# A change to a kernel

A Trainium2 kernel in raw Bass for eight cores. Each change is traced through the code before it is run; then its result is given, and at the end why.

## The inputs

From the reference program:

~~~python
D_MODEL = 1024
BATCH = 1
SEQ = 1024
DEPTH = 1
N_POOL_GROUPS = 4
POOL_WINDOWS = (2, 4, 8, 16)
D_POOL = D_MODEL // 2
POOL_GROUP_DIM = D_POOL // N_POOL_GROUPS
HEAD_DIM = 64
D_ATTN = D_MODEL - D_POOL
N_HEADS = D_ATTN // HEAD_DIM
D_MIX = D_POOL + D_ATTN
D_IN = D_POOL + 3 * D_ATTN
D_FF = ((8 * D_MODEL // 3 + 255) // 256) * 256
CONV_WIDTH = 3
Q_BLOCK = 128
N_MOD = 6
EPS = 1e-6
kernel_name = "hybrid_pool_stickbreaking_convffn_adaln"
_drawn_inputs = setup_inputs
def setup_inputs(seed: int = 0) -> dict:
    key = jax.random.key(seed)
    ks = jax.random.split(key, 20)
    f32 = jnp.float32
    n = lambda k, shape, s: jax.random.normal(k, shape, f32) * s
    return {
        "x": n(ks[0], (BATCH, SEQ, D_MODEL), 1.0),
        "c": n(ks[1], (BATCH, D_MODEL), 1.0),
        "ada_w": n(ks[2], (DEPTH, D_MODEL, N_MOD * D_MODEL), 0.5 * D_MODEL ** -0.5),
        "ada_b": n(ks[3], (DEPTH, N_MOD * D_MODEL), 0.02),
        "norm1_g": 1.0 + n(ks[4], (DEPTH, D_MODEL), 0.05),
        "w_in": n(ks[5], (DEPTH, D_MODEL, D_IN), D_MODEL ** -0.5),
        "pool_w": n(ks[6], (DEPTH, N_POOL_GROUPS, POOL_GROUP_DIM, POOL_GROUP_DIM), POOL_GROUP_DIM ** -0.5),
        "pool_b": n(ks[7], (DEPTH, N_POOL_GROUPS, POOL_GROUP_DIM), 0.02),
        "pool_scale": 1.0 + n(ks[8], (DEPTH, D_POOL), 0.1),
        "q_norm_g": 1.0 + n(ks[9], (DEPTH, HEAD_DIM), 0.05),
        "k_norm_g": 1.0 + n(ks[10], (DEPTH, HEAD_DIM), 0.05),
        "attn_out_g": 1.0 + n(ks[11], (DEPTH, N_HEADS, HEAD_DIM), 0.05),
        "w_out": n(ks[12], (DEPTH, D_MIX, D_MODEL), D_MIX ** -0.5),
        "norm2_g": 1.0 + n(ks[13], (DEPTH, D_MODEL), 0.05),
        "w_up": n(ks[14], (DEPTH, D_MODEL, 2 * D_FF), D_MODEL ** -0.5),
        "conv_w": n(ks[15], (DEPTH, CONV_WIDTH, 2 * D_FF), CONV_WIDTH ** -0.5),
        "conv_b": n(ks[16], (DEPTH, 2 * D_FF), 0.02),
        "w_down": n(ks[17], (DEPTH, D_FF, D_MODEL), D_FF ** -0.5),
    }
def setup_inputs(seed=0):
    import zlib
    import numpy as np
    out = dict(_drawn_inputs(seed))
    spreads = {}
    factors = {'norm1_g': 3.821,
     'pool_b': 8.0,
     'pool_scale': 3.098,
     'q_norm_g': 8.0,
     'k_norm_g': 8.0,
     'attn_out_g': 5.294,
     'norm2_g': 3.852,
     'conv_b': 8.0}
    for name, (base, spread) in spreads.items():
        noise = np.random.default_rng([zlib.crc32(name.encode()), seed]).standard_normal(out[name].shape)
        drawn = base * np.exp(spread * noise) if base else spread * noise
        out[name] = __import__('jax').numpy.asarray(drawn.astype(out[name].dtype))
    for name, factor in factors.items():
        out[name] = (out[name] * factor).astype(out[name].dtype)
    return out
~~~

## The kernel

This version passes the check below. Parts that the changes do not touch are left out, as marked.

~~~python
from contextlib import ExitStack
import numpy as np
import concourse.bass as bass
from concourse import mybir
F32 = mybir.dt.float32
F32R = mybir.dt.float32r
BF16 = mybir.dt.bfloat16
ALU = mybir.AluOpType
ACT = mybir.ActivationFunctionType
AXIS = mybir.AxisListType
P = 128
CORES = 8
S = 1024
D = 1024
KT = D // P
DP = 512
GROUPS = 4
POOL_WINDOWS = (2, 4, 8, 16)
HEADS, HD = 8, 64
PAIRS = HEADS * HD // P
DFF = 2816
FT = DFF // P
NB = S // P
CONV_HALO = 2
HALO = 18
RUN = P // 2
HQ, SEG = RUN + CONV_HALO, RUN + HALO
Q, OWN = 2 * HQ, 2 * SEG
QOFF = HALO - CONV_HALO
EPS = 1e-6
MASKED = -1e30
CH = 1024
HALF = 512
STEPS = NB + 1
MIXED = (1, 2, 3)
FIRST_IN = 4
MASKED_STEPS = 6
UH = HEADS // 2
UC = UH * HQ
NU = 2
SCALE1, SHIFT1, GATE1, SHIFT2, SCALE2, GATE2 = range(6)
ADA_ORDER = (1, 0, 2, 3, 4, 5)
QUARTERS, GATE2_STEPS = 4, 3
KEYS_FIRST, VALUES_FIRST = (1, 2, 3, 4, 0), 3
EARLY = len(KEYS_FIRST)
X_ORDER = (1, 2, 0, 3, 4, 5, 6, 7)
X_NTH = {b: n + 1 for n, b in enumerate(X_ORDER)}
K_NTH = {b: n + 1 for n, b in enumerate(KEYS_FIRST + (5, 6, 7))}
KBUFS = 5
XBUFS = 5
X_HOME = {**{b: (b, XBUFS + b) for b in range(EARLY)}, 5: (0, 1), 6: (3, 2), 7: (4, XBUFS + 4)}
UNITS = (("k", 5), ("k", 6), ("k", 7), ("v", 5), ("v", 6), ("v", 7))
FILL = [(kind, b, k) for kind, b in UNITS for k in range(KT)]
FILL_TO = {1: (4, 8), 2: (11, 15), 3: (19, 22), 4: (26, 29), 5: (33, 36), 6: (40, 44), 7: (48, 48)}
POOL_IN = 1
DOWN_LAG = 2
SUMS_BEFORE = ((16, 17, 18), (19,))
SUMS_IN = tuple(tuple(range(a, b)) for a, b in ((20, 22), (22, 24), (24, 26), (26, 29), (29, 32), (32, 35), (35, 38), (38, 40), (40, 40)))
OUT_FIRST = 5
GATE2_IN = {6: 0, 9: 1, 12: 2, 15: 3}
FIRST = (("c", KT), ("ident", P))
HEAD = (("scale1_b", KT), ("n1", KT), ("q_g", 1), ("k_g", 1))
PAR = (("of_a", len(MIXED)), ("of_b", len(MIXED)), ("bias_a", len(MIXED)), ("bias_b", len(MIXED)), ("last_a", FIRST_IN),
       ("goes_on", FIRST_IN), ("valid", 1), ("ada_b", 5 * KT), ("n2", KT), ("pool_b", GROUPS), ("pool_s", GROUPS),
       ("out_g", PAIRS), ("conv_w", 3 * 2 * FT), ("conv_b", 2 * FT))
TAB = (("headavg", P), ("tri", P), ("keep", Q), ("invcnt", GROUPS * Q))
TAB2 = (("masks", MASKED_STEPS * HQ),)
def columns_of(fields):
    cols, end = {}, 0
    for name, n in fields:
        cols[name] = slice(end, end + n)
        end += n
    return cols, end
FIRST_COL, FIRST_END = columns_of(FIRST)
PAR_COL, PAR_END = columns_of(PAR)
HEAD_COL, HEAD_END = columns_of(HEAD)
TAB_COL, TAB_END = columns_of(TAB)
TAB2_COL, TAB2_END = columns_of(TAB2)
def weight_stream():
    s = [("ada", 0), ("x", 1), ("wk", 0), ("x", 2), ("ada", 1), ("x", 0), ("ada", 2), ("wk", 1), ("x", 3), ("ada", 3), ("x", 4),
         ("ada", 4), ("wk", 2), ("ada", 5), ("ada", 6), ("wk", 3), ("ada", 7), ("wv", 0), ("ada", 8), ("wv", 1), ("ada", 9),
         ("wv", 2), ("ada", 10), ("wv", 3), ("xr", 0), ("ada", 11), ("xr", 1), ("ada", 12), ("xr", 2), ("xr", 3), ("ada", 13),
         ("xr", 4), ("ada", 14), ("ada", 15)]
    s += [("q", j) for j in range(KT // 2)] + [("u", g) for g in range(GROUPS)]
    s += [("ada", n) for n in range(16, 21)] + [("x", 5), ("x", 6), ("xr", 5), ("xr", 6), ("ada", 21), ("x", 7)]
    s += [("ada", 22), ("ada", 23), ("ada", 24), ("xr", 7)]
    s += [("ada", n) for n in range(25, 5 * KT)] + [("out", m) for m in range(KT)]
    for f in range(FT):
        s += [("gate", f), ("val", f), ("down", f)]
        if f % 2 and f < 2 * QUARTERS:
            s += [("gate2", f - 1), ("gate2", f)]
    return s
STREAM = weight_stream()
ROWS_IN = ("x", "xr")
OWN_SLOT = {("xr", 5): 1, ("xr", 6): 0, ("xr", 7): 1, ("ada", 38): 0, ("ada", 39): 1}
RING0 = 5
RING1 = 16
def hybrid_layer(nc, w, cb, head, xb, xr, xo, first, par, tab, tab2, g2b, pw, out):
    with ExitStack() as ctx:
        base = (nc.sbuf_base + 31) // 32 * 32
        top = [base]
        def at(name, shape, dt, off):
            return nc.alloc_sbuf_tensor_at(name, shape, dt, offset=off)
        def take(nbytes):
            off = top[0]
            top[0] = (off + nbytes + 31) // 32 * 32
            assert top[0] <= 229368, top[0]
            return off
        def new(name, shape, dt=F32):
            n = 4 if dt != BF16 else 2
            for d in shape[1:]:
                n *= d
            return at(name, shape, dt, take(n))
# ... lines 114 to 134 left out
        v_rows = [x_buf(f"v_rows{b}", XBUFS + b % 4, [P, HALF], F32, HALF * 4 * (b // 4)) for b in range(NB)]
# ... lines 136 to 150 left out
        kT = [at(f"kT{j}", [P, HALF], F32, kT_at + HALF * 4 * j) for j in range(2)]
# ... lines 152 to 163 left out
        kT_first = at("kT_first", [P, HALF], F32, z_at + HEADS * HQ * 4 * 12)
        v_first = at("v_first", [P, HALF], F32, z_at + HEADS * HQ * 4 * 13)
# ... lines 166 to 184 left out
        ps = ctx.enter_context(nc.psum_tensor("ps", [P, 8, 512], F32))
        KP, VP, KTB, Z0, O0 = 0, 1, 2, 3, 6
        def c_(name, a=0, b=None):
            t, sl = ((head_sb, HEAD_COL[name]) if name in HEAD_COL else (par_sb, PAR_COL[name]) if name in PAR_COL else
                     (tab_sb, TAB_COL[name]) if name in TAB_COL else (first_sb, FIRST_COL[name]))
            return t[:, sl.start + a:(sl.stop if b is None else sl.start + b)]
        def bc(ap, shape, axis):
            return ap.unsqueeze(axis).broadcast_to(shape)
        ident, headavg, tri = c_("ident"), c_("headavg"), c_("tri")
        def sem(name):
            return ctx.enter_context(nc.semaphore(name))
# ... lines 196 to 218 left out
        s_k, s_v, s_kev, s_vev = sem("k_in_psum"), sem("v_in_psum"), sem("k_rows_ready"), sem("v_rows_ready")
        s_kraw, s_vraw = sem("k_raw_out_of_psum"), sem("v_raw_out_of_psum")
        s_ksq, s_ksum, s_krstd, s_kn = sem("k_squared"), sem("k_square_sums"), sem("k_rstd"), sem("k_normed")
        s_kturn, s_kT = sem("k_turned"), sem("kT_ready")
        s_qmixa, s_qmix = sem("mixed_queries_of_run_a"), sem("mixed_queries_ready")
        s_kfirst, s_vfirst = sem("first_block_keys_added"), sem("first_block_values_added")
# ... lines 225 to 243 left out
        W_SLOT = RING0 + RING1
# ... lines 245 to 266 left out
        def arrived(chunk):
            return s_ring[slot_of[chunk]], fill_of[chunk]
        def released(chunk):
            kind, n = chunk
            if kind == "gate2":
                return ((s_g2sum, GATE2_STEPS * (n // 2) + n % 2 + 1),)
            if kind == "q":
                return ((s_qk, 2 * n + 2),)
            return (({"xr": s_xsq, "ada": s_adasum, "down": s_wdlo, "out": s_proj, "gate": s_gate,
                      "val": s_val}[kind], n + 1),)
        def raw(chunk, k=None):
            t = ring[slot_of[chunk]]
            return t[:, :] if k is None else t[:, P * k:P * k + P]
        def half_of(kind, k):
            return raw((kind, k // 2))[:, HALF * (k % 2):HALF * (k % 2) + HALF]
        def flat(ap):
            return ap.rearrange("p a b -> p (a b)")
        def uc(g):
            return slice(UC * g, UC * g + UC)
        def zps(t, g):
            return ps[:, Z0 + (NU * t + g) % 3, 0:UC]
        def runs(ap):
            return ap.rearrange("p (r t) -> p r t", r=2)
        def own_rows(ap):
            return runs(ap)[:, :, CONV_HALO:]
        def taken(ap):
            return runs(ap)[:, :, QOFF:]
        def runs_of(t):
            return (0,) if t < MIXED[0] else (1,) if t > MIXED[-1] else (0, 1)
        def unit_ps(kind, b):
            return ps[:, (KP, VP)[UNITS.index((kind, b)) % 2], :]
        def k_ps(b):
            return ps[:, (Z0 + 2, VP, O0, O0 + 1, KP)[b], :] if b < EARLY else unit_ps("k", b)
        def v_ps(b):
            return ps[:, (VP, O0, O0 + 1, KP, VP)[b], :] if b < 5 else unit_ps("v", b)
        def proj_ps(m):
            return ps[:, KP + m // 3, Q * (m % 3):Q * (m % 3) + Q]
        def y_ps(g):
            return ps[:, VP if g < 3 else KP, Q * (g % 3):Q * (g % 3) + Q]
        def quarter(j):
            return slice(256 * j, 256 * j + 256)
        def residual(engine, j):
            cols = quarter(j)
            return engine.tensor_tensor(out_rows[:, cols], out_rows[:, cols], x2_rows[:, cols], ALU.add)
        def x_cols(b):
            return x_raw[b][:, :], flat(x_hi[b][:, :, :]), flat(x_lo[b][:, :, :])
        def up_ps(f, half):
            return ps[:, Z0 + f % 3 if half == 0 else (KTB, O0, O0 + 1)[f % 3], 0:Q]
        gate2_tile = {j: f for f, j in GATE2_IN.items()}
        def gate2_ps(f):
            return ps[:, (KTB, O0, O0 + 1)[f % 3], 256:512]
        block = ctx.enter_context(nc.Block())
        @block.sync
        def _(sp):
# ... lines 321 to 323 left out
            for chunk in STREAM:
# ... lines 325 to 334 left out
                if prev_in[chunk] is not None:
                    for done in released(prev_in[chunk]):
                        sp.wait_ge(*done)
                if chunk == ("xr", EARLY):
                    sp.wait_ge(s_shv, KT)
# ... lines 340 to 343 left out
                else:
                    src = w[n_w]
                    n_w += 1
                sp.dma_start(ring[j][:, :], src).then_inc(s_ring[j], 16)
                if chunk == ("wk", 3):
                    sp.dma_start(x_own[:, :, :], xo).then_inc(s_xo, 16)
# ... lines 350 to 369 left out
        def _(pool):
            g_ = nc.gpsimd
            g_.memset(ones[:, :], 1.0).then_inc(s_fill, 1)
            g_.memset(zeros_b[:, :], 0.0).then_inc(s_fill, 1)
            g_.memset(q_pad[:, :, :, :, :], 0.0).then_inc(s_fill, 1)
            steps = [0]
            def chained(ins):
                ins.then_inc(s_pool, 1)
                steps[0] += 1
                pool.wait_ge(s_pool, steps[0])
            def pooling():
                u, a, b = (w[:, :, :].rearrange("p g (r t) -> p g r t", r=2) for w in (u_cols, win_a, win_b))
                pool.wait_ge(s_ucols, 2)
                pool.wait_ge(s_loss, NU * 6)
                pool.wait_ge(s_tab, 16)
                pool.wait_ge(s_par, 16)
                chained(g_.tensor_tensor(u[:, :, 0, 0:HALO], u[:, :, 0, 0:HALO],
                                         bc(c_("valid"), [P, GROUPS, HALO], 1), ALU.mult))
                chained(g_.tensor_tensor(a[:, :, :, 1:], u[:, :, :, 1:], u[:, :, :, 0:SEG - 1], ALU.add))
                chained(g_.tensor_tensor(b[:, 1:, :, 3:], a[:, 1:, :, 3:], a[:, 1:, :, 1:SEG - 2], ALU.add))
                chained(g_.tensor_tensor(a[:, 2:, :, 7:], b[:, 2:, :, 7:], b[:, 2:, :, 3:SEG - 4], ALU.add))
                chained(g_.tensor_tensor(b[:, 3, :, 15:], a[:, 3, :, 15:], a[:, 3, :, 7:SEG - 8], ALU.add))
                inv = c_("invcnt").rearrange("p (g r t) -> p g r t", g=GROUPS, r=2)
                for win, g0 in ((a, 0), (b, 1)):
                    chained(g_.tensor_tensor(win[:, g0::2, :, QOFF:], win[:, g0::2, :, QOFF:], inv[:, g0::2, :, :], ALU.mult))
                    g_.tensor_tensor(u[:, g0::2, :, QOFF:], win[:, g0::2, :, QOFF:], u[:, g0::2, :, QOFF:],
                                     ALU.subtract).then_inc(s_pooled, 1)
            def gate2_sums(j):
                a, summed = acc[j % 2], GATE2_STEPS * j
                both = flat(a[:, :, :])
                for half in range(2):
                    chunk = ("gate2", 2 * j + half)
                    pool.wait_ge(*arrived(chunk))
                    blocks = raw(chunk).rearrange("p (k n) -> p k n", k=4)
                    chained(g_.tensor_tensor(blocks, blocks, bc(c_act[:, 4 * half:4 * half + 4], [P, 4, 256], 2), ALU.mult))
                    two = raw(chunk)[:, 0:512]
                    if half == 0:
                        if j >= 2:
                            pool.wait_ge(s_val, gate2_tile[j - 2] + 1)
                        g_.tensor_tensor(both, two, raw(chunk)[:, 512:1024], ALU.add).then_inc(s_g2sum, 1)
                    else:
                        chained(g_.tensor_tensor(two, two, raw(chunk)[:, 512:1024], ALU.add))
                pool.wait_ge(s_g2sum, summed + 1)
                g_.tensor_tensor(both, both, two, ALU.add).then_inc(s_g2sum, 1)
                pool.wait_ge(s_g2sum, summed + 2)
                g_.tensor_tensor(a[:, 0, :], a[:, 0, :], a[:, 1, :], ALU.add).then_inc(s_g2sum, 1)
            pooling()
            pool.wait_ge(s_v, NB)
            pool.wait_ge(s_cact, 1)
            pool.wait_ge(s_h2, KT)
            for j in range(QUARTERS):
                gate2_sums(j)
            pool.wait_ge(s_xrows, 2)
            for j in (0, 2):
                pool.wait_ge(s_fin, j + 1)
                residual(g_, j).then_inc(s_rows[j], 1)
        @block.scalar
        def _(act):
            a_ = nc.scalar
            act.preload_act_table_set("silu_and_others")
            for j, bank in enumerate((KTB, KP)):
                act.wait_ge(s_cps, j + 1)
                a_.activation(c_row[:, HALF * j:HALF * j + HALF], ps[:, bank, :], ACT.Silu).then_inc(s_crow, 1)
            act.preload_act_table_set("natural_log_exp_and_others")
            def wk_high(k):
                act.wait_ge(*arrived(("wk", k // 2)))
                act.wait_ge(s_gain, k + 1)
                a_.activation(wk_hi[:, k, :], half_of("wk", k), ACT.Identity, scale=gain[:, k:k + 1]).then_inc(s_wkhi, 1)
            def wv_high(k):
                act.wait_ge(*arrived(("wv", k // 2)))
                a_.activation(wv_hi[:, k, :], half_of("wv", k), ACT.Identity, scale=gain[:, k:k + 1]).then_inc(s_wvhi, 1)
            def x_high(b):
                act.wait_ge(s_xin[b], 16)
                if b >= EARLY:
                    act.wait_ge(*{5: (s_used, 1), 6: (s_used, 4), 7: (s_v, 5)}[b])
                src, hi, _ = x_cols(b)
                a_.activation(hi, src, ACT.Identity).then_inc(s_xhi, 1)
            def own_squares():
                act.wait_ge(s_xo, 16)
                a_.activation(sq[:, :, :], x_own[:, :, :], ACT.Square).then_inc(s_sq, 1)
            def own_rstd():
                act.wait_ge(s_ms, 1)
                a_.activation(rstd_own[:, :], ps[:, KTB, 0:OWN], ACT.Ln, bias=EPS, scale=1.0 / D).then_inc(s_msread, 1)
                act.wait_ge(s_msread, 1)
                a_.activation(rstd_own[:, :], rstd_own[:, :], ACT.Exp, scale=-0.5).then_inc(s_rstd, 1)
            def own_tile(k):
                act.wait_ge(s_ownnorm, 1)
                act.wait_ge(s_shift, k + 1)
                n = KT * SHIFT1 + k
                a_.activation(h_own[:, k, :], h_own[:, k, :], ACT.Identity, scale=gain[:, k:k + 1],
                              bias=modc[:, n:n + 1]).then_inc(s_hown, 1)
            def row_rstd(b):
                act.wait_ge(*arrived(("xr", b)))
                a_.activation(raw(("xr", b)), raw(("xr", b)), ACT.Square, accum_out=xss[:, b:b + 1]).then_inc(s_xsq, 1)
                act.wait_ge(s_xsq, b + 1)
                a_.activation(rstd_x[:, b:b + 1], xss[:, b:b + 1], ACT.Ln, bias=EPS, scale=1.0 / D).then_inc(s_rstdln, 1)
                act.wait_ge(s_rstdln, b + 1)
                a_.activation(rstd_x[:, b:b + 1], rstd_x[:, b:b + 1], ACT.Exp, scale=-0.5).then_inc(s_rstdx, 1)
            def shift_row(half):
                act.wait_ge(s_shps, half + 1)
                a_.activation(shift_b[:, HALF * half:HALF * half + HALF], ps[:, KTB, :], ACT.Identity).then_inc(s_shb, 1)
            def query_squares():
                act.wait_ge(s_qk, KT)
                for bank, n, lo in ((Z0, 3 * Q, 0), (Z0 + 1, Q, 3 * Q)):
                    a_.activation(qsq[:, lo:lo + n], ps[:, bank, 0:n], ACT.Square).then_inc(s_qsq, 1)
            def query_rstd():
                for j, (bank, n, lo) in enumerate(((Z0 + 2, 3 * Q, 0), (KTB, Q, 3 * Q))):
                    act.wait_ge(s_qms, j + 1)
                    a_.activation(qsq[:, lo:lo + n], ps[:, bank, 0:n], ACT.Ln, bias=EPS).then_inc(s_qrstd, 1)
                act.wait_ge(s_qrstd, 2)
                a_.activation(qsq[:, :], qsq[:, :], ACT.Exp, scale=-0.5).then_inc(s_qrstd, 1)
            def pooled_input(j, bank, a, b):
                act.wait_ge(s_used, (3, 4)[j])
                a_.activation(u_cols[:, a:b, :], ps[:, bank, 0:(b - a) * OWN].rearrange("p (g t) -> p g t", t=OWN),
                              ACT.Identity).then_inc(s_ucols, 1)
            def key_raw(b):
                act.wait_ge(s_k, K_NTH[b])
                a_.activation(k_rows[b][:, :], k_ps(b), ACT.Identity).then_inc(s_kraw, 1)
            def value_raw(b):
                act.wait_ge(s_v, b + 1)
                a_.activation(v_rows[b][:, :], v_ps(b), ACT.Identity).then_inc(s_vraw, 1)
            def key_squares(b):
                act.wait_ge(s_kev, b + 1)
                if b == 1:
                    act.wait_ge(s_setup, 4)
                if b >= 2:
                    act.wait_ge(s_kturn, b - 1)
                a_.activation(ksq[b % 2][:, :], k_rows[b % KBUFS][:, :], ACT.Square).then_inc(s_ksq, 1)
            def key_rstd(b):
                act.wait_ge(s_ksum, b + 1)
                if b:
                    act.wait_ge(s_kn, b)
                a_.activation(krstd[:, :], ksum[:, :], ACT.Ln, bias=EPS, scale=1.0 / HD).then_inc(s_krstd, 1)
                act.wait_ge(s_krstd, 2 * b + 1)
                a_.activation(krstd[:, :], krstd[:, :], ACT.Exp, scale=-0.5).then_inc(s_krstd, 1)
            def key_cols(b):
                act.wait_ge(s_kturn, b + 1)
                if b >= 2:
                    act.wait_ge(s_z, NU * (b - 1))
                    act.wait_ge(s_kfirst, min(b - 1, FIRST_IN))
                a_.activation(kT[b % 2][:, :], ps[:, KTB, :], ACT.Identity).then_inc(s_kT, 1)
            def softlog(t):
                for g in range(NU):
# ... lines 513 to 523 left out
            def weights(t):
                for g in range(NU):
# ... lines 526 to 528 left out
                    for r in runs_of(t):
                        bias = 0.0
                        if t in MIXED:
                            n = MIXED.index(t)
                            bias = c_(("bias_a", "bias_b")[r], n, n + 1)
                        ins = a_.activation(attn[:, UH * g:UH * g + UH, r, :], zps(t, g).rearrange("p (h t) -> p h t", t=HQ), ACT.Exp,
                                            bias=bias)
                    ins.then_inc(s_attn, 1)
            def later_high(t):
                for g in range(NU):
                    act.wait_ge(s_later, NU * t + g + 1)
                    act.wait_ge(s_e, NU * t + g + 1)
                    scale = c_("goes_on", t, t + 1) if t < FIRST_IN else 1.0
                    a_.activation(later_hi[:, uc(g)], later[:, uc(g)], ACT.Identity, scale=scale).then_inc(s_laterhi, 1)
            x_high(1)
            wk_high(0)
            x_high(2)
            wk_high(1)
            x_high(0)
            wk_high(2)
            x_high(3)
            wk_high(3)
            x_high(4)
            for k in range(4, KT):
                wk_high(k)
            own_squares()
            for k in range(6):
                wv_high(k)
            own_rstd()
            for b in KEYS_FIRST[:4]:
                key_raw(b)
            for k in range(6, KT):
                wv_high(k)
            for k in range(KT):
                if k < EARLY:
                    row_rstd(k)
                own_tile(k)
            for b in range(VALUES_FIRST):
                value_raw(b)
            shift_row(0)
            key_squares(0)
            key_rstd(0)
# ... lines 571 to 617 left out
            act.wait_ge(s_first, 16)
            a_.activation(c_act[:, :], c_("c"), ACT.Silu).then_inc(s_cact, 1)
            for j in range(2):
                act.wait_ge(s_xturn, j + 1)
                a_.activation(x2_rows[:, 512 * j:512 * j + 512], ps[:, O0 + j, :], ACT.Identity).then_inc(s_xrows, 1)
            def conv_base(f, half, src, dst, ready):
                j = FT * half + f
                act.wait_ge(ready, f + 1)
                if f >= 2:
                    act.wait_ge(s_ff, f - 1)
                a_.activation(runs(dst[f % 2][:, :]), own_rows(src), ACT.Identity,
                              scale=c_("conv_w", 2 * 2 * FT + j, 2 * 2 * FT + j + 1),
                              bias=c_("conv_b", j, j + 1)).then_inc(s_cbase, 1)
            def ff_high(f):
                act.wait_ge(s_ff, f + 1)
                if f > DOWN_LAG:
                    act.wait_ge(s_down, f - DOWN_LAG)
                a_.activation(ff_hi[f % (DOWN_LAG + 1)][:, :], ff[f % 2][:, :], ACT.Identity).then_inc(s_ffhi, 1)
# ... lines 636 to 648 left out
        def _(dve):
            v_ = nc.vector
            links = [0]
            def chained(ins):
                ins.then_inc(s_dchain, 1)
                links[0] += 1
                dve.wait_ge(s_dchain, links[0])
            def add_bias(which):
                a = KT * which
                return v_.tensor_tensor(modc[:, a:a + KT], mod_sum[:, a:a + KT], c_("ada_b", a, a + KT), ALU.add)
            def ada_sum(n):
                dve.wait_ge(*arrived(("ada", n)))
                src = raw(("ada", n))
                v_.scalar_tensor_tensor(out=src, in0=src, scalar=1.0, in1=c_row, op0=ALU.mult, op1=ALU.mult,
                                        accum_out=mod_sum[:, n:n + 1]).then_inc(s_adasum, 1)
            def gain_of(k):
                dve.wait_ge(s_adasum, k + 1)
                v_.tensor_scalar(gain[:, k:k + 1], mod_sum[:, k:k + 1], modc[:, k:k + 1], c_("n1", k, k + 1), ALU.add,
                                 ALU.mult).then_inc(s_gain, 1)
            def shift_of(k):
                n = KT * SHIFT1 + k
                dve.wait_ge(s_adasum, n + 1)
                if k == 0:
                    dve.wait_ge(s_par, 16)
                v_.tensor_scalar(modc[:, n:n + 1], mod_sum[:, n:n + 1], c_("ada_b", n, n + 1), None,
                                 ALU.add).then_inc(s_shift, 1)
            def wk_low(k):
                dve.wait_ge(s_wkhi, k + 1)
                v_.scalar_tensor_tensor(out=wk_lo[:, k, :], in0=half_of("wk", k), scalar=gain[:, k:k + 1],
                                        in1=wk_hi[:, k, :].bitcast(F32), op0=ALU.mult,
                                        op1=ALU.subtract).then_inc(s_wklo, 1)
            def wv_low(k):
                dve.wait_ge(s_wvhi, k + 1)
                v_.scalar_tensor_tensor(out=wv_lo[:, k, :], in0=half_of("wv", k), scalar=gain[:, k:k + 1],
                                        in1=wv_hi[:, k, :].bitcast(F32), op0=ALU.mult,
                                        op1=ALU.subtract).then_inc(s_wvlo, 1)
            def x_low(b):
                dve.wait_ge(s_xhi, X_NTH[b])
                src, hi, lo = x_cols(b)
                v_.tensor_tensor(lo, src, hi.bitcast(F32), ALU.subtract).then_inc(s_xlo, 1)
            def shift_product(kind, k):
                n = KT * SHIFT1 + k
                total, done = ((shift_sum[0], s_shk), (shift_sum[1], s_shv))[kind == "wv"]
                dve.wait_ge(s_shift, k + 1)
                if k == 0:
                    ins = v_.tensor_scalar(total[:, :], half_of(kind, k), modc[:, n:n + 1], None, ALU.mult)
                else:
                    dve.wait_ge(done, k)
                    ins = v_.scalar_tensor_tensor(out=total[:, :], in0=half_of(kind, k), scalar=modc[:, n:n + 1],
                                                  in1=total[:, :], op0=ALU.mult, op1=ALU.add)
                ins.then_inc(done, 1)
            def normed_rows(dst, src, b, cols):
                return v_.scalar_tensor_tensor(out=dst, in0=src, scalar=rstd_x[:, b:b + 1], in1=shift_b[:, cols],
                                               op0=ALU.mult, op1=ALU.add)
            def key_rows(b):
                rows = k_rows[b % KBUFS][:, :]
                dve.wait_ge(s_rstdx, b + 1)
                dve.wait_ge(s_shb, 1)
                if 0 < b < EARLY:
                    dve.wait_ge(s_kraw, b)
                    src = rows
                else:
                    dve.wait_ge(s_k, K_NTH[b])
                    if b >= KBUFS:
                        dve.wait_ge(s_kn, b - KBUFS + 1)
                    src = k_ps(b)
                normed_rows(rows, src, b, slice(0, HALF)).then_inc(s_kev, 1)
            def value_rows(b):
                dve.wait_ge(s_rstdx, b + 1)
                dve.wait_ge(s_shb, 2)
                if b < 5:
                    dve.wait_ge(s_vraw, b + 1)
                    src = v_rows[b][:, :]
                else:
                    dve.wait_ge(s_v, b + 1)
                    src = v_ps(b)
                normed_rows(v_rows[b][:, :], src, b, slice(HALF, 2 * HALF)).then_inc(s_vev, 1)
            def key_sums(b):
                dve.wait_ge(s_ksq, b + 1)
                if b:
                    dve.wait_ge(s_krstd, 2 * b)
                v_.tensor_reduce(ksum[:, :], ksq[b % 2][:, :].rearrange("p (h d) -> p h d", d=HD), AXIS.X,
                                 ALU.add).then_inc(s_ksum, 1)
            def key_norm(b):
                dve.wait_ge(s_krstd, 2 * b + 2)
                v_.tensor_tensor(kn[b % 2][:, :].rearrange("p (h d) -> p h d", d=HD),
                                 k_rows[b % KBUFS][:, :].rearrange("p (h d) -> p h d", d=HD),
                                 bc(krstd[:, :], [P, HEADS, HD], 2), ALU.mult).then_inc(s_kn, 1)
            def losses(t):
                for g in range(NU):
                    dve.wait_ge(s_ln, NU * t + g + 1)
                    if t:
                        dve.wait_ge(s_e, NU * (t - 1) + g + 1)
                    v_.scalar_tensor_tensor(out=loss[:, uc(g)], in0=zps(t, g), scalar=0.0, in1=soft[:, uc(g)],
                                            op0=ALU.max, op1=ALU.add).then_inc(s_loss, 1)
            def later_sums(t):
                for g in range(NU):
                    dve.wait_ge(s_loss, NU * t + g + 1)
                    if t == 0:
                        v_.tensor_copy(later[:, uc(g)], loss[:, uc(g)]).then_inc(s_later, 1)
                        continue
                    dve.wait_ge(s_laterlo, NU * (t - 1) + g + 1)
                    scale = c_("goes_on", t - 1, t) if t <= FIRST_IN else 1.0
                    v_.scalar_tensor_tensor(out=later[:, uc(g)], in0=later[:, uc(g)], scalar=scale, in1=loss[:, uc(g)],
                                            op0=ALU.mult, op1=ALU.add).then_inc(s_later, 1)
            def later_low(t):
                for g in range(NU):
                    dve.wait_ge(s_laterhi, NU * t + g + 1)
                    scale = c_("goes_on", t, t + 1) if t < FIRST_IN else 1.0
                    v_.scalar_tensor_tensor(out=later_lo[:, uc(g)], in0=later[:, uc(g)], scalar=scale,
                                            in1=later_hi[:, uc(g)].bitcast(F32), op0=ALU.mult,
                                            op1=ALU.subtract).then_inc(s_laterlo, 1)
            def pick(total, src, b, done):
                if b == 0:
                    ins = v_.tensor_scalar(total[:, :], src[:, :], c_("last_a", 0, 1), None, ALU.mult)
                else:
                    dve.wait_ge(done, b)
                    ins = v_.scalar_tensor_tensor(out=total[:, :], in0=src[:, :], scalar=c_("last_a", b, b + 1), in1=total[:, :],
                                                  op0=ALU.mult, op1=ALU.add)
                ins.then_inc(done, 1)
            def pick_keys(b):
                dve.wait_ge(s_kT, b + 1)
                pick(kT_first, kT[b % 2], b, s_kfirst)
            def pick_values(b):
                dve.wait_ge(s_vev, b + 1)
                pick(v_first, v_rows[b], b, s_vfirst)
            def mixed_queries(n):
                q = q_mix[n][:, :, :, :].rearrange("p h m t -> p (h m) t")
                a, b = (q_pad[:, :, :, r, :].rearrange("p h m t -> p (h m) t") for r in range(2))
                v_.tensor_scalar(q, a, c_("of_a", n, n + 1), None, ALU.mult).then_inc(s_qmixa, 1)
                dve.wait_ge(s_qmixa, n + 1)
                v_.scalar_tensor_tensor(out=q, in0=b, scalar=c_("of_b", n, n + 1), in1=q, op0=ALU.mult,
                                        op1=ALU.add).then_inc(s_qmix, 1)
            def pool_maps():
                dve.wait_ge(s_y, 1)
                for g in range(GROUPS):
                    v_.tensor_scalar(mix[:, g, :], y_ps(g), c_("pool_b", g, g + 1), c_("pool_s", g, g + 1), ALU.add,
                                     ALU.mult).then_inc(s_mixp, 1)
            def gate2_quarter(j, f):
                cols = quarter(j)
                if j == 0:
                    dve.wait_ge(s_g2b, 16)
                v_.tensor_tensor(gate2_b[:, cols], gate2_ps(f), gate2_b[:, cols], ALU.add).then_inc(s_g2, 1)
            def padded_queries():
                dve.wait_ge(s_qrstd, 3)
                dve.wait_ge(s_setup, 1)
                dve.wait_ge(s_fill, 3)
                for bank, n, m in ((Z0, 3, 0), (Z0 + 1, 1, 3)):
                    for par in range(2):
                        rows = slice(HD * par, HD * par + HD)
                        v_.scalar_tensor_tensor(out=q_pad[rows, par, m:m + n, :, :].rearrange("p m r t -> p (m r t)"),
                                                in0=ps[rows, bank, 0:n * Q], scalar=qk_gain[rows, :],
                                                in1=qsq[rows, Q * m:Q * (m + n)],
                                                op0=ALU.mult, op1=ALU.mult).then_inc(s_qpad, 1)
            def scale_of(k):
                ada_sum(k)
                gain_of(k)
            dve.wait_ge(s_head, 16)
# ... lines 807 to 837 left out
            for k in range(1, KT):
                ada_sum(KT + k)
                shift_of(k)
                if k + 2 < KT:
# ... lines 842 to 847 left out
                if k == 4:
                    dve.wait_ge(s_fill, 2)
                    v_.tensor_scalar(negones[:, :], ones[:, :], -1.0, None, ALU.mult).then_inc(s_setup, 1)
                    dve.wait_ge(s_first, 16)
                    v_.tensor_copy(ident_b[:, :], ident).then_inc(s_setup, 1)
                if k == 5:
                    dve.wait_ge(s_tab2, 16)
                    v_.tensor_copy(flat(mask_b[:, :, :]), tab2_sb[:, TAB2_COL["masks"]]).then_inc(s_setup, 1)
            for k in range(3):
                shift_product("wv", k)
            key_rows(0)
            shift_product("wv", 3)
            key_sums(0)
            shift_product("wv", 4)
            key_norm(0)
            for k in range(5, KT):
                shift_product("wv", k)
            key_rows(1)
            key_rows(2)
            key_sums(1)
            key_rows(3)
            key_norm(1)
            for n in SUMS_BEFORE[0]:
                ada_sum(n)
            for b in range(VALUES_FIRST):
                value_rows(b)
            padded_queries()
            key_rows(4)
            value_rows(3)
            dve.wait_ge(s_qpad, 4)
            for n in range(2):
                mixed_queries(n)
            for n in SUMS_BEFORE[1]:
                ada_sum(n)
            for t in range(STEPS):
                if t:
                    later_low(t - 1)
                losses(t)
                if t == 8:
                    pool_maps()
                if t + 1 < STEPS:
                    later_sums(t)
                if t < 3:
                    x_low(t + 5)
                if t < 6:
                    key_sums(t + 2)
                if t == 0:
                    value_rows(4)
                elif t in (2, 3, 4):
                    key_rows(t + 3)
                elif t in (5, 6, 7):
                    value_rows(t)
                if t < 6:
                    key_norm(t + 2)
                if t == 1:
                    dve.wait_ge(s_z, NU * MIXED[0] + NU)
                    mixed_queries(2)
                if t < FIRST_IN:
                    pick_keys(t)
                    pick_values(t)
                for n in SUMS_IN[t]:
                    ada_sum(n)
            dve.wait_ge(s_adasum, 5 * KT)
            dve.wait_ge(s_osq, 1)
            for which in (GATE1, SHIFT2):
                add_bias(which).then_inc(s_mod, 1)
            chained(add_bias(SCALE2))
            v_.scalar_tensor_tensor(out=gain[:, KT:2 * KT], in0=modc[:, KT * SCALE2:KT * SCALE2 + KT], scalar=1.0,
                                    in1=c_("n2"), op0=ALU.add, op1=ALU.mult).then_inc(s_mod, 1)
            for p in range(PAIRS):
                dve.wait_ge(s_orstd, 2 * (p // 2) + 2)
                v_.scalar_tensor_tensor(out=mix[:, GROUPS + p, :], in0=ps[:, O0 + p // 2, Q * (p % 2):Q * (p % 2) + Q],
                                        scalar=c_("out_g", p, p + 1), in1=osq[:, Q * p:Q * p + Q], op0=ALU.mult,
                                        op1=ALU.mult).then_inc(s_mixo, 1)
            dve.wait_ge(s_mod, 3)
# ... lines 923 to 927 left out
            def shifted(k):
                sl = slice(Q * k, Q * k + Q)
                dve.wait_ge(s_h2a, k + 1)
                col = KT * SHIFT2 + k
                v_.scalar_tensor_tensor(out=h2[:, sl], in0=h2[:, sl], scalar=modc[:, col:col + 1], in1=c_("keep"),
                                        op0=ALU.add, op1=ALU.mult).then_inc(s_h2, 1)
            dve.wait_ge(s_rstd2, 2)
# ... lines 935 to 941 left out
            def taps(f, half, dst):
# ... lines 943 to 946 left out
                for j in (1, 0):
# ... lines 948 to 950 left out
                    if j:
                        ins.then_inc(s_ctap, 1)
                        dve.wait_ge(s_ctap, 2 * f + half + 1)
                    else:
                        ins.then_inc(s_conv, 1)
            def ff_low(f):
                dve.wait_ge(s_ffhi, f + 1)
                j = f % (DOWN_LAG + 1)
                if f > DOWN_LAG:
                    dve.wait_ge(s_down, f - DOWN_LAG)
                v_.tensor_tensor(ff_lo[j][:, :], ff[f % 2][:, :], ff_hi[j][:, :].bitcast(F32),
                                 ALU.subtract).then_inc(s_fflo, 1)
# ... lines 963 to 979 left out
            def gated(j):
                h, lo = divmod(256 * j, 512)
                dve.wait_ge(s_down, (FT - 1, FT + 1)[h])
                v_.tensor_tensor(out_rows[:, quarter(j)], ps[:, KP + h, lo:lo + 256], gate2_b[:, quarter(j)],
                                 ALU.mult).then_inc(s_fin, 1)
# ... lines 985 to 993 left out
        def _(pe):
            t_ = nc.tensor
            def zero(bank, n):
                return t_.matmul(ps[:, bank, 0:n], zeros_b[:, 0:P], zeros_b[:, 0:n], start=True, stop=True)
            def add(dst, lhsT, rhs):
                return t_.matmul(dst, lhsT, rhs, start=False, stop=True, skip_group_check=True)
            def own_mean_squares():
                pe.wait_ge(s_fill, 2)
                pe.wait_ge(s_sqsum, 1)
                t_.matmul(ps[:, KTB, 0:OWN], ones[:, :], sq_sum[:, :], start=True, stop=True).then_inc(s_ms, 1)
            def gate2_rows(j, f):
                pe.wait_ge(s_g2sum, GATE2_STEPS * (j + 1))
                return t_.matmul(gate2_ps(f), ones[:, :], acc[j % 2][:, 0, :], start=True, stop=True, skip_group_check=True)
            def column_tile(dst, chunk, moving):
                pe.wait_ge(*arrived(chunk))
                for k in range(KT):
                    mm = t_.matmul(dst, raw(chunk, k), moving(k), start=(k == 0), stop=(k == KT - 1))
                return mm
            def pooled_input(g):
                dst = ps[:, O0 + g // 3, OWN * (g % 3):OWN * (g % 3) + OWN]
                column_tile(dst, ("u", g), lambda k: h_own[:, k, :]).then_inc(s_used, 1)
            def products(b, k, dst, w_hi, w_lo):
                hi, lo = x_hi[b][:, k, :], x_lo[b][:, k, :]
                t_.matmul(dst, hi, w_hi[:, k, :], start=(k == 0), stop=False)
                t_.matmul(dst, hi, w_lo[:, k, :], start=False, stop=False)
                return t_.matmul(dst, lo, w_hi[:, k, :], start=False, stop=(k == KT - 1))
            def keys(b, k):
                pe.wait_ge(s_wklo, k + 1)
                if k == 0:
                    pe.wait_ge(s_xlo, X_NTH[b])
                    if b >= EARLY:
                        pe.wait_ge(*{5: (s_vraw, 4), 6: (s_vraw, 5), 7: (s_kev, 6)}[b])
                mm = products(b, k, k_ps(b), wk_hi, wk_lo)
                if k == KT - 1:
                    mm.then_inc(s_k, 1)
            def values(b, k):
                pe.wait_ge(s_wvlo, k + 1)
                if k == 0:
                    pe.wait_ge(s_xlo, X_NTH[b])
                    pe.wait_ge(*((s_kraw, b + 1) if b < 4 else {4: (s_vraw, 1), 5: (s_kev, 7), 6: (s_kev, 8), 7: (s_vev, 6)}[b]))
                mm = products(b, k, v_ps(b), wv_hi, wv_lo)
                if k == KT - 1:
                    mm.then_inc(s_v, 1)
            def fill(steps):
                for kind, b, k in steps:
                    (keys if kind == "k" else values)(b, k)
            def queries(k):
                pe.wait_ge(s_hown, k + 1)
                pe.wait_ge(*arrived(("q", k // 2)))
                for m in range(PAIRS):
                    mm = add(ps[:, Z0 + m // 3, Q * (m % 3):Q * (m % 3) + Q], half_of("q", k)[:, P * m:P * m + P],
                             taken(h_own[:, k, :]))
                mm.then_inc(s_qk, 1)
            def shift_row(half):
                pe.wait_ge(*((s_shk, s_shv)[half], KT))
                pe.wait_ge(*((s_msread, s_shb)[half], 1))
                t_.matmul(ps[:, KTB, :], ones[:, :], shift_sum[half][:, :], start=True, stop=True).then_inc(s_shps, 1)
            def query_means():
                pe.wait_ge(s_avg, 16)
                for j, (dst, n, lo) in enumerate(((Z0 + 2, 3 * Q, 0), (KTB, Q, 3 * Q))):
                    pe.wait_ge(s_qsq, j + 1)
                    pe.wait_ge(*((s_kev, 1) if j == 0 else (s_shb, 2)))
                    t_.matmul(ps[:, dst, 0:n], headavg, qsq[:, lo:lo + n], start=True, stop=True).then_inc(s_qms, 1)
            def turn_keys(b):
                pe.wait_ge(s_kn, b + 1)
                if b == 0:
                    pe.wait_ge(s_qrstd, 2)
                    pe.wait_ge(s_first, 16)
                else:
                    pe.wait_ge(s_kT, b)
                for p in range(PAIRS):
                    mm = t_.transpose(ps[:, KTB, P * p:P * p + P], kn[b % 2][:, P * p:P * p + P], ident)
                mm.then_inc(s_kturn, 1)
            def scores(t):
                if t == NB:
                    pe.wait_ge(s_kfirst, FIRST_IN)
                else:
                    pe.wait_ge(s_kT, t + 1)
                keys_of = kT_first if t == NB else kT[t % 2]
                if t in MIXED:
# ... lines 1074 to 1084 left out
            def exponents(t):
                for g in range(NU):
                    pe.wait_ge(s_loss, NU * t + g + 1)
                    mm = add(zps(t, g), tri, loss[:, uc(g)])
                    if t:
                        pe.wait_ge(s_laterlo, NU * (t - 1) + g + 1)
                        add(zps(t, g), negones[:, :], later_hi[:, uc(g)])
                        mm = add(zps(t, g), negones[:, :], later_lo[:, uc(g)])
                    mm.then_inc(s_e, 1)
            def outputs(t):
                if t == NB:
                    pe.wait_ge(s_vfirst, FIRST_IN)
                else:
                    pe.wait_ge(s_vev, t + 1)
                pe.wait_ge(s_attn, NU * t + NU)
                v = v_first if t == NB else v_rows[t]
# ... lines 1101 to 1106 left out
            def project(m, es):
                if 0 in es:
                    pe.wait_ge(*arrived(("out", m)))
                for e in es:
                    mm = add(proj_ps(m), raw(("out", m), e), mix[:, e, :])
                return mm
            pe.wait_ge(s_fill, 1)
            pe.wait_ge(s_cb, 16)
            for j, bank in enumerate((KTB, KP)):
                t_.matmul(ps[:, bank, :], ones[0:1, :], c_line[:, HALF * j:HALF * j + HALF], start=True, stop=True).then_inc(s_cps, 1)
            pe.wait_ge(s_fill, 2)
# ... lines 1118 to 1121 left out
                    keys(b, k)
            for k in range(2):
                keys(0, k)
            for b in (1, 2, 0):
                keys(b, 2)
            for k in range(3):
                keys(3, k)
            for b in (1, 2, 0, 3):
                keys(b, 3)
            for k in range(4):
                keys(4, k)
            for k in range(4, KT):
                if k == KT - 1:
                    own_mean_squares()
                for b in KEYS_FIRST:
                    keys(b, k)
            for k in range(KT):
                for b in range(VALUES_FIRST):
                    values(b, k)
            for k in range(3):
                values(3, k)
            shift_row(0)
            for k in range(3, KT):
                values(3, k)
            for k in range(6):
                queries(k)
            shift_row(1)
            for k in range(6, KT):
                queries(k)
            pe.wait_ge(s_vraw, 3)
            pooled_input(0)
            query_means()
            pooled_input(1)
            turn_keys(0)
            pooled_input(2)
# ... lines 1157 to 1164 left out
            for t in range(1, STEPS):
# ... lines 1166 to 1173 left out
                if t < NB:
                    done, end = FILL_TO[t - 1][1] if t > 1 else 0, FILL_TO[t]
                    fill(FILL[done:end[0]])
                    exponents(t)
# ... lines 1178 to 1180 left out
            pe.wait_ge(s_kev, NB)
            pe.wait_ge(s_vev, NB)
            for g in range(GROUPS):
                mm = t_.matmul(y_ps(g), wpool[:, g, :], taken(u_cols[:, g, :]), start=True, stop=True)
            mm.then_inc(s_y, 1)
            exponents(NB)
            pe.wait_ge(s_mixp, GROUPS)
            zero(KP, 3 * Q)
            zero(VP, 3 * Q)
            pe.wait_ge(s_kT, NB)
            zero(KTB, 2 * Q)
            project(0, range(GROUPS))
# ... lines 1193 to 1205 left out
            for m in range(KT):
                project(m, (GROUPS + 2, GROUPS + 3)).then_inc(s_proj, 1)
            for m in range(KT):
                pe.wait_ge(s_sq2, m + 1)
# ... lines 1210 to 1218 left out
            def up(f, half):
                chunk = (("gate", "val")[half], f)
                dst = up_ps(f, half)
                if f >= 3:
                    pe.wait_ge(s_conv, 2 * f - 5 + half)
                elif half and f:
                    pe.wait_ge(s_xrows, f)
                mm = column_tile(dst, chunk, lambda k: h2[:, Q * k:Q * k + Q])
                if half and f in GATE2_IN:
                    mm = gate2_rows(GATE2_IN[f], f)
                mm.then_inc(s_gate if half == 0 else s_val, 1)
# ... lines 1230 to 1259 left out
def tiles(a, k):
    return np.ascontiguousarray(a.reshape(k, P, -1).transpose(1, 0, 2))
def lay_out(i):
    ada, w_in, w_out, w_up, w_dn = (np.asarray(i[n])[0] for n in ("ada_w", "w_in", "w_out", "w_up", "w_down"))
# ... lines 1264 to 1277 left out
        src, lo = {"u": (w_in, P * n), "out": (w_out, P * n), "gate": (w_up, P * n), "val": (w_up, DFF + P * n)}[kind]
# ... lines 1279 to 1294 left out
    head = np.concatenate([col(ada_b[ADA_ORDER[SCALE1]]), col(i["norm1_g"]), np.tile(np.asarray(i["q_norm_g"])[0], 2)[:, None],
                           np.tile(np.asarray(i["k_norm_g"])[0], 2)[:, None]], 1)
# ... lines 1297 to 1301 left out
    last_a = n // 2
# ... lines 1303 to 1306 left out
    xr = np.stack([np.ascontiguousarray(xT[:, P * b:P * b + P].T) for b in block_of[:NB]])
# ... lines 1308 to 1324 left out
def build_program(nc):
    n_w = sum(c[0] not in ROWS_IN for c in STREAM)
    shapes = {"w": (n_w, P, CH), "cb": (1, D), "head": (P, HEAD_END), "xb": (NB, P, CH), "xr": (NB, P, D), "xo": (P, KT, OWN),
              "first": (P, FIRST_END), "par": (P, PAR_END), "tab": (P, TAB_END), "tab2": (P, TAB2_END), "g2b": (P, D), "pw": (P, GROUPS, P)}
    aps = [nc.dram_tensor(name, shape, F32, kind="ExternalInput").ap() for name, shape in shapes.items()]
    out = nc.dram_tensor("rows", (P, D), F32, kind="ExternalOutput").ap()
    hybrid_layer(nc, *aps, out)
# ... lines 1332 to 1338 left out
        xb, xr, xo, par_n, tab_n, tab2 = core_arrays(n, xT, par, tab)
# ... lines 1340 to 1347 left out
~~~

## The check

Each version is built for the chip and then run in the instruction-level simulator with its race detector on. The run must end, and the outputs must be finite and agree with the reference within bounds. A version can fail by a data race, a semaphore race, a deadlock, NaN or inf, wrong values, a read of memory that it has not written, or a refusal by the build. The simulator fills memory that was never written with NaN and refuses most reads of bytes that still belong to an earlier tile.

## Change 1, to the kernel above

~~~diff
--- before.py
+++ after.py
@@ -394,6 +394,20 @@
                     chained(g_.tensor_tensor(win[:, g0::2, :, QOFF:], win[:, g0::2, :, QOFF:], inv[:, g0::2, :, :], ALU.mult))
                     g_.tensor_tensor(u[:, g0::2, :, QOFF:], win[:, g0::2, :, QOFF:], u[:, g0::2, :, QOFF:],
                                      ALU.subtract).then_inc(s_pooled, 1)
+            def pick(total, src, b, done):
+                if b == 0:
+                    ins = g_.tensor_scalar(total[:, :], src[:, :], c_("last_a", 0, 1), None, ALU.mult)
+                else:
+                    pool.wait_ge(done, b)
+                    ins = g_.scalar_tensor_tensor(out=total[:, :], in0=src[:, :], scalar=c_("last_a", b, b + 1), in1=total[:, :],
+                                                  op0=ALU.mult, op1=ALU.add)
+                ins.then_inc(done, 1)
+            def pick_keys(b):
+                pool.wait_ge(s_kT, b + 1)
+                pick(kT_first, kT[b % 2], b, s_kfirst)
+            def pick_values(b):
+                pool.wait_ge(s_vev, b + 1)
+                pick(v_first, v_rows[b], b, s_vfirst)
             def gate2_sums(j):
                 a, summed = acc[j % 2], GATE2_STEPS * j
                 both = flat(a[:, :, :])
@@ -413,6 +427,9 @@
                 g_.tensor_tensor(both, both, two, ALU.add).then_inc(s_g2sum, 1)
                 pool.wait_ge(s_g2sum, summed + 2)
                 g_.tensor_tensor(a[:, 0, :], a[:, 0, :], a[:, 1, :], ALU.add).then_inc(s_g2sum, 1)
+            for b in range(FIRST_IN):
+                pick_keys(b)
+                pick_values(b)
             pooling()
             pool.wait_ge(s_v, NB)
             pool.wait_ge(s_cact, 1)
@@ -758,20 +775,6 @@
                     v_.scalar_tensor_tensor(out=later_lo[:, uc(g)], in0=later[:, uc(g)], scalar=scale,
                                             in1=later_hi[:, uc(g)].bitcast(F32), op0=ALU.mult,
                                             op1=ALU.subtract).then_inc(s_laterlo, 1)
-            def pick(total, src, b, done):
-                if b == 0:
-                    ins = v_.tensor_scalar(total[:, :], src[:, :], c_("last_a", 0, 1), None, ALU.mult)
-                else:
-                    dve.wait_ge(done, b)
-                    ins = v_.scalar_tensor_tensor(out=total[:, :], in0=src[:, :], scalar=c_("last_a", b, b + 1), in1=total[:, :],
-                                                  op0=ALU.mult, op1=ALU.add)
-                ins.then_inc(done, 1)
-            def pick_keys(b):
-                dve.wait_ge(s_kT, b + 1)
-                pick(kT_first, kT[b % 2], b, s_kfirst)
-            def pick_values(b):
-                dve.wait_ge(s_vev, b + 1)
-                pick(v_first, v_rows[b], b, s_vfirst)
             def mixed_queries(n):
                 q = q_mix[n][:, :, :, :].rearrange("p h m t -> p (h m) t")
                 a, b = (q_pad[:, :, :, r, :].rearrange("p h m t -> p (h m) t") for r in range(2))
@@ -902,9 +905,6 @@
                 if t == 1:
                     dve.wait_ge(s_z, NU * MIXED[0] + NU)
                     mixed_queries(2)
-                if t < FIRST_IN:
-                    pick_keys(t)
-                    pick_values(t)
                 for n in SUMS_IN[t]:
                     ada_sum(n)
             dve.wait_ge(s_adasum, 5 * KT)
~~~

### Trace

1. The diff, hunk by hunk.
- Hunk 1 adds `pick`, `pick_keys` and `pick_values` to the GpSimd program, using `g_.tensor_scalar` and `g_.scalar_tensor_tensor`. They touch `kT_first`, `v_first`, `kT[0..1]`, `v_rows[0..3]`, `last_a`, `s_kT`, `s_vev`, `s_kfirst` and `s_vfirst`.
- Hunk 2 calls them for b = 0..3 before `pooling()`.
- Hunk 3 removes the same three helpers from the Vector program.
- Hunk 4 removes the calls at t = 0..3 of the Vector step loop, after `mixed_queries` and before `ada_sum`.

2. Operands. `kT` is `[P, HALF]` F32 in SBUF, and so are `kT_first`, `v_first` and `v_rows`. `c_("last_a", b, b + 1)` is a `[P, 1]` slice of `par_sb`, also in SBUF. No PSUM operand appears, so the rule that GpSimd cannot touch PSUM is kept. A multiply by a per-partition scalar and a multiply-add are ordinary elementwise work. The kernel otherwise gives GpSimd only `memset` and `tensor_tensor`. Is the three-operand form accepted on that engine? The Trainium skill does not say. No printed line refuses it, but this remains a risk of the build.

3. Same-engine order on GpSimd. b = 0 writes `kT_first` and raises `s_kfirst` to 1. b = 1 reads and rewrites it after `pool.wait_ge(done, b)`, which is `s_kfirst >= 1`. b = 3 waits for 3 and leaves 4. `v_first` follows the same pattern with `s_vfirst`. The Trainium skill's GPSIMD page says consecutive Pool instructions are no barrier between cores and asks for a wait on the producer's semaphore. Every link has that wait. Between `pick_keys(b)` and `pick_values(b)` no written bytes are shared.

4. Is `last_a` loaded before the first GpSimd read? The new code does not wait for `s_par`; the only GpSimd wait for it is later, in `pooling()`. The first pick waits for `s_kT >= 1`. That comes from `key_cols(0)` on ScalarE, after `s_kturn >= 1`. PE raises that after `s_kn >= 1`, and Vector raises that in `key_norm(0)`. Vector reached `key_norm(0)` after `shift_product("wv", 0)`, which waits for `s_shift >= 1`. `shift_of(0)` did `dve.wait_ge(s_par, 16)` before its increment. The chain orders the DMA before the pick. The wait is indirect but complete.

5. Reads of `kT`. Pick b reads `kT[b % 2]` after `s_kT >= b + 1`. The next writer of the buffer is `key_cols(b + 2)`, which waits for `s_kfirst >= min(b + 1, 4)`. With b = 0, `key_cols(2)` needs `s_kfirst` 1, so pick 0 is done. With b = 3, `key_cols(5)` needs 4. `key_cols(6)` and `key_cols(7)` also need 4. Could the pick see keys of block b + 2? No: that writer cannot run until the pick has completed.

6. Reads of `v_rows`. `pick_values(b)` waits for `s_vev >= b + 1`. Vector makes rows 0, 1 and 2 and then row 3 before the step loop, in block order, so the count names the block. `v_rows[4..7]` share a home with `v_rows[0..3]`, but at byte offset `HALF * 4 * (b // 4)` = 2048. A row is 2048 bytes, so the halves are disjoint. `X_HOME` places x blocks 5 to 7 in buffers 0, 1, 3, 2, 4 and 9, while `v_rows[0..3]` live in buffers 5 to 8. No overwrite falls on the picks.

7. Consumers. `scores(NB)` waits for `s_kfirst >= FIRST_IN`, and `outputs(NB)` waits for `s_vfirst >= FIRST_IN`. Each semaphore has one incrementing engine and exactly four increments. Counts and thresholds are unchanged, so no semaphore race arises from two producers.

8. Could the new order close a cycle? GpSimd does its three memsets first, so `s_fill` still reaches 3. It then waits for `s_kT` 1, `s_vev` 1, up to 4 and 4. `s_vev` 4 is reached by `value_rows(3)` before the step loop. `s_kT` 3 needs `s_kfirst` 1, which GpSimd has already given, and `s_kT` 4 needs `s_kfirst` 2, likewise given. None of these chains needs `s_pooled` or `s_g2sum`, which GpSimd raises only afterwards. `pooling()` waits for `s_loss` 12, which Vector reaches at t = 5, later than the picks' inputs. There is no cycle.

9. Waits that leave Vector: `s_kT >= t + 1` and `s_vev >= t + 1` for t = 0..3, and the self waits of `pick` on `s_kfirst` and `s_vfirst`. Did `s_kT` protect `kn`? `key_norm(t + 2)` overwrites `kn[t % 2]`. Its input `s_krstd` comes after `s_ksum`, which comes after `s_ksq`; `key_squares(t + 2)` waits for `s_kturn >= t + 1`. The transposes of block t are therefore finished without the removed wait. `ksum` and `krstd` keep their own waits. `later_low`, `losses` and `later_sums` wait for `s_laterhi`, `s_e` and `s_laterlo`. `x_low(5)` writes buffer 1, where sync loads x block 5 first; `x_high(5)` waits for that load and for `s_used >= 1`, and `x_low` follows it. `x_low(6)` and `x_low(7)` follow `s_used` 4 and `s_v` 5. `value_rows(5)` waits for `s_v >= 6`.

10. Did others lean on `s_kfirst` as proof of Vector progress? ScalarE's `key_cols` writes only `kT`. Its next `key_squares` over `ksq[b % 2]` is covered by `s_kturn >= b - 1`, which follows `s_kn` and so `key_sums(b - 2)`. `krstd` is covered by `s_kn >= b`. The printed PE steps wait for `s_loss`, `s_laterlo` and `s_vev` on their own account.

11. The picks now start earlier. Formerly pick 0 came after `losses(0)`, `x_low(5)` and `value_rows(4)` on Vector. Now it needs only `s_kT >= 1`, which follows `turn_keys(0)`. PE may then still be in `pooled_input(2)` or later work. `kT_first` and `v_first` sit at `z_at + 2112 * 12` and `z_at + 2112 * 13`. Do those bytes hold something a late reader still needs, such as `h_own` or a raw x block? The lines that place `z_at` and the other tensors are left out, so no overlap can be shown. Slots of 2112 bytes hold a 2048-byte tensor, so the two do not overlap each other.

12. Values. The GpSimd formulas are those of the removed Vector code, operand for operand, on F32. One nonzero selection among `last_a` entries gives the same sum, within fp32 rounding. No NaN source appears, since b = 0 writes without reading the total.

13. Weighing. All printed orderings close: the `last_a` read through `s_kT`, `s_kn` and `s_shift`; the `kT` overwrite through `s_kfirst`; and the totals through their self waits. Two open points remain. The first is whether the build takes the fused scalar form on GpSimd, which would be met first. The second is an unseen overlay under `kT_first` or `v_first` with the earlier start. The riskiest new access is the first `last_a` read, closed by `dve.wait_ge(s_par, 16)` in `shift_of(0)`. The forecast is a pass, with moderate confidence.

Verdict before the run: it passes the check (chance of passing: 57 in 100).

### Result

The version was refused by the build.

~~~text
ValueError: I-515: Engine Pool is invalid for TensorScalarPtr instruction. Must be DVE. A scalar_tensor_tensor runs only on the Vector engine (DVE), and the compiler refuses the program. Use nc.vector.scalar_tensor_tensor
  line 369, in hybrid_layer: @block.gpsimd
  line 431, in _: pick_keys(b)
  line 407, in pick_keys: pick(kT_first, kT[b % 2], b, s_kfirst)
  line 402, in pick: ins = g_.scalar_tensor_tensor(out=total[:, :], in0=src[:, :], scalar=c_("last_a", b, b + 1), in1=total[:, :],
~~~

## Trying a fix

The message refuses `scalar_tensor_tensor` on Pool: that instruction runs only on the Vector engine. Change 1 moved `pick` to `g_` with its fused `else` branch, the line at 402. The `tensor_scalar` branch for `b == 0` was traced first and accepted; step 2 left the fused form open. Both `pick_keys` and `pick_values` use this branch, and no other printed `g_` call is fused. A repair that keeps the picks on Pool needs a separate product, a place for it, and waits around both instructions. `v_rows[7]` serves: `x_lo[3]`, likely the earlier owner of its bytes, is last read by `values(3)`, ahead of `turn_keys(1)`. `value_rows(7)` must then wait for `s_vfirst` 4. Waiting for `s_kn` 3 before the picks also restores the old start after `key_norm(2)`, for tensors that may share the totals' bytes.

~~~diff
--- before.py
+++ after.py
@@ -399,8 +399,9 @@
                     ins = g_.tensor_scalar(total[:, :], src[:, :], c_("last_a", 0, 1), None, ALU.mult)
                 else:
-                    pool.wait_ge(done, b)
-                    ins = g_.scalar_tensor_tensor(out=total[:, :], in0=src[:, :], scalar=c_("last_a", b, b + 1), in1=total[:, :],
-                                                  op0=ALU.mult, op1=ALU.add)
+                    product = v_rows[NB - 1]
+                    chained(g_.tensor_scalar(product[:, :], src[:, :], c_("last_a", b, b + 1), None, ALU.mult))
+                    ins = g_.tensor_tensor(total[:, :], total[:, :], product[:, :], ALU.add)
                 ins.then_inc(done, 1)
+                pool.wait_ge(done, b + 1)
             def pick_keys(b):
                 pool.wait_ge(s_kT, b + 1)
@@ -428,4 +429,5 @@
                 pool.wait_ge(s_g2sum, summed + 2)
                 g_.tensor_tensor(a[:, 0, :], a[:, 0, :], a[:, 1, :], ALU.add).then_inc(s_g2sum, 1)
+            pool.wait_ge(s_kn, 3)
             for b in range(FIRST_IN):
                 pick_keys(b)
@@ -740,4 +742,6 @@
                     dve.wait_ge(s_v, b + 1)
                     src = v_ps(b)
+                    if b == NB - 1:
+                        dve.wait_ge(s_vfirst, FIRST_IN)
                 normed_rows(v_rows[b][:, :], src, b, slice(HALF, 2 * HALF)).then_inc(s_vev, 1)
             def key_sums(b):
~~~

For the picks Pool now issues only `tensor_scalar` and `tensor_tensor`. `chained` orders each product before its add, and the wait on `done` orders each add before the scratch is rewritten. The `s_kn` wait needs no pick, since the old Vector order reached `key_norm(2)` first; the `s_vfirst` wait comes at t = 7, long after its inputs. The remaining risk is a left-out tensor sharing the second half of buffer 8, or a left-out reader of `s_pool`. A pass is likely. Chance of passing: 80 in 100.

The patched version passed the check.

The run confirms that Pool can issue the picks as a `tensor_scalar` and a `tensor_tensor`, and that `v_rows[7]` works as scratch in the simulator; the patched version was not run on a chip. The patch cures the fault. The scratch and the `s_kn` wait rest on guesses at left-out lines. No run tested that wait alone, so its need is not proven, and it gives up the picks' earlier start.

## Why change 1 failed

The rule that decides the case comes from the message: a `scalar_tensor_tensor` runs only on the Vector engine. Before the change, `pick` issued it through `v_`, which kept that rule. The branch for b > 0 is first taken by `pick_keys(1)`, and the builder stops there. No semaphore value or schedule matters, because the refusal comes while the program is being built.

On a chip. The build refuses this version, so no program exists and nothing reaches a chip.

The trace in hindsight. Step 2 went wrong. It asked "Is the three-operand form accepted on that engine?", answered that no printed line refuses it, and left it as a remaining risk. Calling the operation "ordinary elementwise work" was the unchecked assumption: arithmetic that is simple need not have an opcode on both engines. The printed code gave a hint, though not a proof: every printed `scalar_tensor_tensor` before the change is issued through `v_`, while the printed GpSimd program issues only `memset` and `tensor_tensor`, even where it scales by a broadcast through `bc(...)`. Step 13 then named the point as what would be met first and still forecast a pass.

Step 11 left open an overlay under `kT_first` or `v_first`. The refusal came before it could be tested, and the patched version waits for `s_kn` 3 before the first pick, so its pass does not show whether the earlier start was safe.

To carry over. When a change moves an instruction to another engine, check that the engine accepts that exact instruction form before tracing its semaphores. A `scalar_tensor_tensor` must stay on the Vector engine, even though `tensor_tensor` is accepted on GpSimd.
